# A change to a kernel

A Trainium2 kernel in raw Bass. Each change is traced through the code before it is run; then its result is given, and at the end why.

## The inputs

From the reference program:

~~~python
D_MODEL = 1024
BATCH = 1
SEQ = 512
DEPTH = 2
DEC_BATCH = 8
DEC_SEQ = 4
PAST_LEN = 4096
PAGE_SIZE = 128
MIX_WIDTH = D_MODEL
H_GLA = 4
DV_GLA = (MIX_WIDTH // 2) // H_GLA
DK_GLA = DV_GLA // 2
GATE_RANK = 16
GATE_TEMP = 16.0
H_RET = 4
DK_RET = (MIX_WIDTH // 2) // H_RET
DV_RET = DK_RET
D_FF = ((8 * D_MODEL // 3 + 127) // 128) * 128
CHUNK = 64
ROPE_BASE = 10000.0
EPS = 1e-6
PROJ_SIZES = (H_GLA * DK_GLA, H_GLA * DK_GLA, H_GLA * DV_GLA, H_GLA * DV_GLA, GATE_RANK,
              H_RET * DK_RET, H_RET * DK_RET, H_RET * DV_RET, H_RET * DV_RET)
PROJ_COLS = sum(PROJ_SIZES)
kernel_name = "hymba_gla_retnet_macaron_step"
_drawn_inputs = setup_inputs
def setup_inputs(seed: int = 0) -> dict:
    key = jax.random.key(seed)
    ks = jax.random.split(key, 16)
    f = jnp.float32
    nrm = lambda k, shape, s: jax.random.normal(k, shape, f) * s
    return {
        "x_prompt": nrm(ks[0], (BATCH, SEQ, D_MODEL), 1.0),
        "x_sample": nrm(ks[1], (DEC_BATCH, DEC_SEQ, D_MODEL), 1.0),
        "state_gla": nrm(ks[2], (DEPTH, DEC_BATCH, H_GLA, DK_GLA, DV_GLA), 2.0),
        "state_ret": nrm(ks[3], (DEPTH, DEC_BATCH, H_RET, DK_RET, DV_RET), 2.0),
        "norm_g": 1.0 + nrm(ks[4], (DEPTH, 6, D_MODEL), 0.05),
        "w1_gu": nrm(ks[5], (DEPTH, D_MODEL, 2 * D_FF), D_MODEL ** -0.5),
        "w1_down": nrm(ks[6], (DEPTH, D_FF, D_MODEL), D_FF ** -0.5),
        "w2_gu": nrm(ks[7], (DEPTH, D_MODEL, 2 * D_FF), D_MODEL ** -0.5),
        "w2_down": nrm(ks[8], (DEPTH, D_FF, D_MODEL), D_FF ** -0.5),
        "w_in": nrm(ks[9], (DEPTH, D_MODEL, PROJ_COLS), D_MODEL ** -0.5),
        "w_a2": nrm(ks[10], (DEPTH, GATE_RANK, H_GLA * DK_GLA), GATE_RANK ** -0.5),
        "b_a": nrm(ks[11], (DEPTH, H_GLA * DK_GLA), 0.1),
        "gn_gla": 1.0 + nrm(ks[12], (DEPTH, H_GLA * DV_GLA), 0.05),
        "gn_ret": 1.0 + nrm(ks[13], (DEPTH, H_RET * DV_RET), 0.05),
        "w_out": nrm(ks[14], (DEPTH, MIX_WIDTH, D_MODEL), MIX_WIDTH ** -0.5),
    }
def setup_inputs(seed=0):
    import zlib
    import numpy as np
    out = dict(_drawn_inputs(seed))
    spreads = {}
    factors = {}
    for name, (base, spread) in spreads.items():
        noise = np.random.default_rng([zlib.crc32(name.encode()), seed]).standard_normal(out[name].shape)
        drawn = base * np.exp(spread * noise) if base else spread * noise
        out[name] = __import__('jax').numpy.asarray(drawn.astype(out[name].dtype))
    for name, factor in factors.items():
        out[name] = (out[name] * factor).astype(out[name].dtype)
    return out
~~~

## The kernel

This version passes the check below. Parts that the changes do not touch are left out, as marked.

~~~python
from contextlib import ExitStack
import concourse.bass as bass
from concourse import mybir
F32 = mybir.dt.float32
F32R = mybir.dt.float32r
U8 = mybir.dt.uint8
ALU = mybir.AluOpType
ACT = mybir.ActivationFunctionType
AX = mybir.AxisListType
P = 128
EPS = 1e-6
LN_EXP = "natural_log_exp_and_others"
GATE_TEMP = 16.0
SPLIT_SLOTS = 4
UNITS = 4
UNIT_KT = 8
CH = 128
LEVELS = (64, 32, 16, 8, 4, 2, 1)
PLAIN_GROUPS = 3
TERM_INPUTS = (4, 5, 6, 0, 1, 2, 3)
C_ORDER = ("c11", "u2", "u3", "u4_c22", "c12", "c21")
# ... lines 22 to 34 left out
def trunk_kernel(nc, x_prompt, x_sample, state_gla, state_ret, norm_g, w1_gu, w1_down, w2_gu, w2_down,
                 w_in, w_a2, b_a, gn_gla, gn_ret, w_out, consts, masks,
                 y_prompt, y_sample, gla_p, ret_p, gla_s, ret_s, gammas):
    DEPTH, NS, HG, DKG, DV = state_gla.shape
# ... lines 39 to 41 left out
    TS = NS * DS
    T = TP + TS
    HALF = T // 2
    TA = 2 * CH
    TOK = (slice(0, TA), slice(TA, T))
    KD = D // P
    KP = KD // 2
    FF = w1_down.shape[1]
    KF = FF // P
    GR = w_a2.shape[1]
    NCH = TP // CH
    HA = HG + HR
    QT = HG * DKG // P
    NN = norm_g.shape[1]
    DOWN_KT = [(KF + UNITS - 1 - u) // UNITS for u in range(UNITS)]
    FULL_KT = [KD] * UNITS
    HELD_UNITS = (0, 1, 2)
    HELD = sum(DOWN_KT[u] for u in HELD_UNITS)
    cc, _ = const_layout(HR, T, TS, NS)
# ... lines 61 to 81 left out
    TILE0 = 2 * PLAIN_GROUPS
    NPAIR = KF - TILE0
    TH = T // 2
    KH = KD // 2
    NTERM = len(TERM_INPUTS)
    FIRST_HIGH = 4
    LATE = (NTERM - FIRST_HIGH) * KH
    AWAY0, AWAY1 = KF - LATE, KF - 1
    NAWAY = AWAY1 - AWAY0
    assert NPAIR % 2 == 0 and LATE == 12
# ... lines 92 to 96 left out
    SCORE_SLOT = {t + 1: s for t, s in PROD_SLOT.items() if s not in ("q", "k")}
    SCORE_SLOT.update({21: NL, 22: NL + 1})
    TAKE_SLOT = {t + 1: n for t, n in SCORE_SLOT.items()}
# ... lines 100 to 103 left out
    S = NCH
    QUADS = P // TS
    KR, KG = HR * P, QT * P
    IN_ORDER = (1, 2, 3, 0) + tuple(range(4, NIN))
# ... lines 108 to 118 left out
    UPDATE_ORDER = tuple(range(HG, HA)) + tuple(range(HG))
    with ExitStack() as ctx:
# ... lines 121 to 124 left out
        def sig(name, per_layer):
            return Signal(sem(name), per_layer)
        def overlay(*tensors):
            out = []
            with ExitStack() as place:
                for name, shape, dt in tensors:
                    out.append(place.enter_context(nc.sbuf_tensor(name, shape, dt)))
            return out
# ... lines 133 to 154 stand in the diff
        xs_hi, xs_lo = overlay(("xs_hi", [P, KD, T], F32R), ("xs_lo", [P, KD, T], F32R))
        y, = overlay(("y", [P, KD, T], F32))
        _, held = overlay(("ahead_of_held", [P, KD * T], F32), ("held", [P, HELD, 2, P], F32R))
        ret_state, gla_state, v_gla_s, v_split, k_split = overlay(
            ("ret_state", [P, HR, NS, DV], F32), ("gla_state", [P, QT, NS, DV], F32),
            ("v_gla_s", [TS, HG, P], F32), ("v_split", [P, HA, P], F32R),
            ("k_split", [P, HR * P + QT * P], F32R))
        _, v_spread, k_spread = overlay(
            ("ahead_of_spread", [P, (HR + QT) * NS * DV + HG * P], F32), ("v_spread", [P, HA, P], F32),
            ("k_spread", [P, HR + QT, P], F32))
        xb, = overlay(("xb", [P, NTERM, 2, KH, TH], F32R))
        sb("xs_place", [P, 2 * KD * T])
        h_lo, h_hi = overlay(("h_lo", [P, KF, T], F32R), ("h_hi", [P, KF, T], F32R))
        _, t_2 = overlay(("ahead_of_t_2", [P, (LATE + TILE0) * T], F32), ("t_2", [P, KH, TH], F32))
        _, xn = overlay(("ahead_of_xn", [P, (KF + 9) * T], F32), ("xn", [P, 4, KH, TH], F32))
        x_tok, vec_rows, mask_rows = overlay(("x_tok", [P, NCH + 1, D], F32), ("vec_rows", [P, P], F32),
                                             ("mask_rows", [P, masks.shape[1]], F32))
        y_tok, = overlay(("y_tok", [P, NCH + 1, D], F32))
        (qk_a, b_cum, e_buf, k_lvl, _, q_dec, k_dec, v_t, g_t, q_r, k_r, a_gla, a_gla_s, a_ret_s,
         w_a2_sb) = overlay(
# ... lines 175 to 184 left out
        v_tok, k_tok, a_ret, s_ret, o_tok, rms, v_ret_s = overlay(
# ... lines 186 to 190 left out
        v_rows, = overlay(("v_rows", [P, 2, HA, P], F32R))
        _, y_out, o_lo, o_hi = overlay(("ahead_of_v_t", [P, 7 * QT * T + QT * HALF], F32), ("y_out", [P, KD, T], F32),
                                       ("o_lo", [P, HA, T], F32R), ("o_hi", [P, HA, T], F32R))
        assert KD == HA == 2 * HR
        _, x_sq = overlay(("ahead_of_g_t", [P, (7 * QT + HA) * T + QT * HALF], F32), ("x_sq", [P, KD, T], F32))
        _, q_lvl = overlay(("ahead_of_g_t2", [P, (7 * QT + HA) * T + QT * HALF], F32), ("q_lvl", [P, QT, HALF], F32))
        _, w_third = overlay(("ahead_of_a_gla", [P, (7 * QT + 2 * HA + 2 * HR) * T + QT * HALF], F32),
                             ("w_third", [P, UNIT_KT, 2, P], F32R))
        _, w_fourth = overlay(("ahead_of_fourth", [P, 7 * QT * T + QT * HALF - 2 * UNIT_KT * P], F32),
                              ("w_fourth", [P, UNIT_KT, 2, P], F32R))
        sb("h_place", [P, 2 * KF * T])
# ... lines 202 to 206 left out
        ps = ctx.enter_context(nc.psum_tensor("ps", [P, 8, 512], F32))
# ... lines 208 to 211 left out
        def bank_part(bank, a):
            return ps[:, bank, 512 - TA:512] if a == 0 else ps[:, bank + 1, 0:T - TA]
# ... lines 214 to 219 left out
        term_hi = [w_hi[:, j] for j in range(SPLIT_SLOTS)] + [late_hi[:, 0], late_hi[:, 1], last_hi[:, :, :]]
        term_lo = [w_lo[:, j] for j in range(SPLIT_SLOTS)] + [late_lo[:, j] for j in range(NTERM - SPLIT_SLOTS)]
# ... lines 222 to 236 left out
        split_ready = [sem(f"split_ready{i}") for i in range(SPLIT_SLOTS)]
        split_used = [sem(f"split_used{i}") for i in range(SPLIT_SLOTS)]
# ... lines 239 to 252 left out
        y_scaled = sig("y_scaled", 3 * 2 * KP)
        gate_scaled, up_scaled = sig("gate_scaled", 2 * TILE0), sig("up_scaled", 2 * TILE0)
        gate_silu, h_prod = sig("gate_silu", 2 * TILE0), sig("h_prod", 2 * TILE0)
        xn_ready, t_ready = sig("xn_ready", 2 * KD), sig("t_ready", 2 * 4)
# ... lines 257 to 263 stand in the diff
        hh_ready, h_ready = sig("hh_ready", 2 * KF), sig("h_ready", 2 * KF)
        in_read = sig("in_read", NIN)
        z_ready, z_abs, z_min = sig("z_ready", 1), sig("z_abs", 1), sig("z_min", 1)
        z_exp, z_ln, log_gate, b_ready = sig("z_exp", 1), sig("z_ln", 1), sig("log_gate", 1), sig("b_ready", 1)
# ... lines 268 to 295 left out
        def wait(eng, signal, l, i):
            eng.wait_ge(signal.sem, signal.at(l, i))
# ... lines 298 to 301 left out
        UNIT_ORDER = tuple((u, half) for u in range(UNITS) for half in range(2))
        PAIR_ORDER = ((0, 0), (1, 0), (0, 1), (1, 1)) + UNIT_ORDER[4:]
        def wait_unit(eng, g, u):
            eng.wait_ge(split_used[split_slot(u, 1)], 2 * g + (u // 2 + 2))
        def plain_end(l, f):
# ... lines 307 to 326 stand in the diff
            if n:
                wait_done(eng, l, f, n - 1, j)
            elif j < SPLIT_SLOTS:
                eng.wait_ge(split_used[j], 2 * plain_end(l, f) + 1)
            elif (l, f) != (0, 0):
# ... lines 332 to 339 stand in the diff
            return t_2[:, :, :] if c_ == 6 else xn[:, {0: 0, 1: 1, 2: 3, 3: 2, 4: 0, 5: 2}[c_], :, :]
        def wait_away(eng, l, f, t):
            eng.wait_ge(sent_away, 16 * ((2 * l + f) * NAWAY + t - AWAY0 + 1))
        def wait_in_tile(eng, l, t):
            wait_unit(eng, l * GROUPS + (WIN + (t - 1) // UNITS), (t - 1) % UNITS)
# ... lines 345 to 350 left out
        def wait_x(eng, l, q, a, k):
            if l == 0 and q == 0:
                eng.wait_ge(x_ready.sem, a * (KP + 1) + k // 2 + 1)
            else:
                eng.wait_ge(x_ready.sem, X0 + (l * 3 + q - 1) * 2 * KP + a * KP + k // 2 + 1)
# ... lines 356 to 364 left out
        def ahead_of_wait(eng):
            eng.wait_ge(loaded, LOADS)
# ... lines 367 to 373 left out
        def _(sp):
            sp.dma_start(cst[:, :], consts[:, 0:TAB0]).then_inc(loaded, 16)
            for c_ in range(NCH // 2):
                sp.dma_start(x_tok[:, c_, :], x_prompt[0, c_ * P:(c_ + 1) * P, :]).then_inc(x_loaded[c_], 16)
            def unit(g, u, rows, kt):
                sp.wait_ge(split_ready[split_slot(u, 1)], 2 * g + (u // 2 + 1))
                sp.sem_inc(units_issued, 1)
                sp.dma_start(raw[:, u, 0:kt, :], rows.rearrange("(k p) m -> p k m", p=P)).then_inc(raw_ready[u], 16)
# ... lines 382 to 384 left out
                    unit(g, u, w[l, k0 * P:(k0 + kts[u]) * P, cols], kts[u])
                    k0 += kts[u]
            def load_next(l, f, n, e, w_gu, w_down):
                u = 2 * (n % 2) + e
# ... lines 389 to 396 stand in the diff
                if n < NPAIR:
                    col = (TILE0 + n) * P + e * FF
                    sp.dma_start(raw[:, u, :, :], w_gu[l, :, col:col + P].rearrange("(k p) m -> p k m", p=P))\
                        .then_inc(pair_loaded[u], 16)
                else:
                    k0 = sum(DOWN_KT[:u])
                    sp.dma_start(raw[:, u, 0:DOWN_KT[u], :],
                                 w_down[l, k0 * P:(k0 + DOWN_KT[u]) * P, 0:P].rearrange("(k p) m -> p k m", p=P))\
                        .then_inc(raw_ready[u], 16)
            def send_away(l, f, t):
                wait(sp, h_ready, l, f * KF + t)
                sp.dma_start(h_away[2 * l + f, :, t - AWAY0, :], low_away[:, :].bitcast(F32)).then_inc(sent_away, 16)
            def fetch(l, f, part):
                wait_done(sp, l, f, NPAIR - 1, part)
                t0, t1 = AWAY0 + part * KH, min(AWAY0 + (part + 1) * KH, AWAY1)
                wait_away(sp, l, f, t1 - 1)
                sp.dma_start(h_lo[:, t0 - AWAY0:t1 - AWAY0, :].bitcast(F32), h_away[2 * l + f, :, t0 - AWAY0:t1 - AWAY0, :])\
                    .then_inc(fetched[part], 16)
            def ffn(l, f, w_gu, w_down):
                with sp.Fori(0, PLAIN_GROUPS) as i:
# ... lines 417 to 422 left out
                for n in range(NPAIR):
                    load_next(l, f, n + 2, 1, w_gu, w_down)
                    if AWAY0 <= TILE0 + n - 1 < AWAY1:
                        send_away(l, f, TILE0 + n - 1)
                    if n + 3 < NPAIR + 2:
# ... lines 428 to 430 left out
                with sp.Fori(1, DOWN_GROUPS // 2) as m:
                    k_parts(l * GROUPS + DOWN[f] + m, w_down, l, bass.ds(m * P, P), DOWN_KT)
                if f == 0:
                    wait_done(sp, l, f, NPAIR - 1, 6)
                    sp.dma_start(tab[:, :], consts[:, TAB0:]).then_inc(tables_loaded, 16)
                with sp.Fori(DOWN_GROUPS // 2, DOWN_GROUPS) as m:
                    k_parts(l * GROUPS + DOWN[f] + m, w_down, l, bass.ds(m * P, P), DOWN_KT)
            for l in range(DEPTH):
                ffn(l, 0, w1_gu, w1_down)
                for j, (_, col) in enumerate(IN_GROUPS):
                    for u in range(UNITS):
                        unit(l * GROUPS + (WIN + j), u, w_in[l, :, col + u * P:col + (u + 1) * P], KD)
                for j in range(OUT_GROUPS):
                    for u in range(UNITS):
                        unit(l * GROUPS + (WOUT + j), u, w_out[l, :, j * (UNITS * P) + u * P:j * (UNITS * P) + (u + 1) * P], KD)
                    if j == 0:
                        sp.wait_ge(in_read.sem, l * NIN + NIN)
                        for h in range(HR):
                            sp.dma_start(ret_state[:, h, :, :], state_ret[l, :, h].rearrange("b k v -> k b v"))\
                                .then_inc(states_loaded, 16)
                        for q in range(QT):
                            sp.dma_start(gla_state[:, q, :, :], state_gla[l, :, 2 * q:2 * q + 2]
# ... lines 453 to 455 left out
            sp.wait_ge(y_copied, 4)
            sp.dma_start(y_rows[:, 0:2, :], y_tok[:, 0:2, :]).then_inc(stored, 16)
            sp.wait_ge(y_copied, 6)
            sp.dma_start(y_rows[:, 2:4, 0:W], y_tok[:, 2:4, 0:W]).then_inc(stored, 16)
            sp.wait_ge(y_copied_dve, 2)
            sp.dma_start(y_rows[:, 2:4, W:2 * W], y_tok[:, 2:4, W:2 * W]).then_inc(stored, 16)
            sp.wait_ge(y_copied, 7)
            sp.wait_ge(y_copied_dve, 3)
            sp.dma_start(y_sample.rearrange("b t d -> (b t) d"), y_tok[0:TS, NCH, :]).then_inc(stored, 16)
            sp.wait_ge(stored, 4 * 16)
        @block.gpsimd
        def _(pool):
            for s in range(SPLIT_SLOTS):
                pool.sem_inc(split_ready[s], 2)
            pool.wait_ge(loaded, LOADS)
            def group(g, kts, order=UNIT_ORDER, keep=(), own={}):
                for i, (u, half) in enumerate(order):
                    _, k0, n = half_units(kts[u])[half]
                    hi, lo = weight_place(u, half, k0, n, u in keep, own.get(u))
                    pool.wait_ge(hi_split, g * (2 * UNITS) + (i + 1))
                    pool.tensor_tensor(lo, raw[:, u, k0:k0 + n, :], hi.bitcast(F32), ALU.subtract)\
# ... lines 477 to 500 left out
            def term_low(l, f, n, j):
                wait_high(pool, l, f, n, j)
                pool.tensor_tensor(term_lo[j], term_source(n, j), term_hi[j].bitcast(F32), ALU.subtract)\
                    .then_inc(outer_ready.sem, 1)
            for l in range(DEPTH):
                for f in range(2):
# ... lines 507 to 515 stand in the diff
                    if f == 0:
                        wait(pool, a_high, l, 0)
                        pool.tensor_tensor(a_w[:, :, GR:2 * GR], a_raw[:, :, :], a_w[:, :, 0:GR].bitcast(F32),
                                           ALU.subtract).then_inc(a_split.sem, 1)
                        group(l * GROUPS + WIN, FULL_KT, own=THIRD_OWN)
# ... lines 521 to 527 left out
        def _(pe):
            for s in range(SPLIT_SLOTS):
# ... lines 530 to 532 left out
            def products(wh, wl, hi, lo, kx, bank, start, stop, parts=(0, 1), turn=0):
                for n, (w, v, k) in enumerate(((wh, hi, kx), (wh, lo, (kx + turn) % KF), (wl, hi, kx))):
                    for a in parts:
                        mm = pe.matmul(bank_part(bank, a), w, v[:, k, TOK[a]], start=(start and n == 0),
                                       stop=(stop and n == 2))
                return mm
            def unit(g, u, kt, hi, lo, k0, bank, first, last, before_k=None, halves=(0, 1), turn=0):
                for half, h0, n in half_units(kt):
# ... lines 541 to 544 left out
                    for k in range(n):
                        if before_k:
                            before_k(k0 + h0 + k)
                        mm = products(w_hi[:, s, k, :], w_lo[:, s, k, :], hi, lo, k0 + h0 + k, bank, first and h0 + k == 0,
                                      last and h0 + k == kt - 1, turn=turn)
                    mm.then_inc(split_used[s], 1)
            def keep_clock_up(n, bank):
                for _ in range(n):
                    pe.matmul(ps[:, bank, 0:2 * P], ones, cst[:, 0:2 * P], start=True, stop=True)
            def pre_stats(l, q):
                wait(pe, xsq_step, l, q * KP + KP - 1)
                for cols, place in STATS_PLACE:
                    mm = pe.matmul(place, ones, x_sq[:, 0, cols], start=True, stop=True)
                mm.then_inc(pre_sum.sem, 1)
# ... lines 559 to 564 stand in the diff
                    wait_term(pe, l, f, n, j)
                    if n == 0:
                        wait(pe, xb_ready, l, f * NTERM + j)
                        if j in (0, 4):
                            wait(pe, up_scaled, l, f * TILE0 + TILE0 - 2 + j // 4)
                    elif j == 0:
# ... lines 571 to 576 stand in the diff
                                           start=(k == 0 and m == 0), stop=(k == KH - 1 and m == 2))
                    mm.then_inc(term_done.sem, 1)
            def turn_inputs(j, a):
                for d in (2 * j, 2 * j + 1):
                    for c_ in range(2 * a, 2 * a + 2):
# ... lines 582 to 621 left out
            def ffn(l, f):
# ... lines 623 to 625 left out
                elif l == 0:
# ... lines 627 to 630 left out
                for i in range(1, PLAIN_GROUPS):
                    for par in range(2):
                        wait(pe, up_scaled, l, f * TILE0 + 2 * i + par - 2)
                        up_chunk(g0 + i, par)
                for n in range(NPAIR):
                    pair_terms(l, f, n)
                wait_c(pe, l, f, NPAIR - 1, "u4_c22")
                def wait_h(k):
                    if not AWAY0 <= k < AWAY1:
                        wait(pe, h_ready, l, f * KF + k)
                    elif (k - AWAY0) % KH == 0:
                        pe.wait_ge(fetched[(k - AWAY0) // KH], 16 * (2 * l + f + 1))
# ... lines 643 to 747 left out
            def turn(l, c_):
# ... lines 749 to 753 left out
                elif c_ == 1:
                    wait(pe, o_normed, l, 0)
                elif c_ == 2:
# ... lines 757 to 885 left out
            def step(l, kind, c_):
                if kind == "turn":
                    turn(l, c_)
                elif kind == "scores":
# ... lines 890 to 938 left out
            def last_out_tiles(l):
# ... lines 940 to 943 left out
                def part(u, a, half):
                    _, k0, n = half_units(KD)[half]
# ... lines 946 to 1017 left out
        def _(act):
# ... lines 1019 to 1031 left out
            def split_high(g, u, kts, halves_of=(0, 1), keep=False, own=None):
                for half in halves_of:
                    if half == 0:
                        act.wait_ge(raw_ready[u], g * 16 + 16)
                    _, k0, n = half_units(kts[u])[half]
                    if not keep and own is None:
                        act.wait_ge(split_used[split_slot(u, half)], 2 * g + (u // 2 + 1))
                    hi, _ = weight_place(u, half, k0, n, keep, own)
                    act.activation(hi, raw[:, u, k0:k0 + n, :], ACT.Copy).then_inc(hi_split, 1)
# ... lines 1041 to 1047 left out
            def pre_norm(l, q, first=0):
# ... lines 1049 to 1071 left out
                elif q == 1:
# ... lines 1073 to 1080 left out
            def plain_tile(l, f, t):
                wait(act, gate_scaled, l, f * TILE0 + t)
                act.activation(tmp[:, 0, :], tmp[:, 0, :], ACT.Silu).then_inc(gate_silu.sem, 1)
            def plain_high(l, f, t):
                wait(act, h_prod, l, f * TILE0 + t)
                act.activation(h_hi[:, t, :], tmp[:, 0, :], ACT.Copy).then_inc(hh_ready.sem, 1)
            def term_split(l, f, n, j):
                if j in (0, 1):
                    wait_pair(act, l, f, n, 2 * (n % 2))
                elif j == 6:
                    wait_pair(act, l, f, n, 2 * (n % 2) + 1)
                else:
                    wait_sum(act, l, f, n, {2: 2, 3: 1, 4: 3, 5: 4}[j])
                wait_slot(act, l, f, n, j)
                act.activation(term_hi[j], term_source(n, j), ACT.Copy).then_inc(term_high.sem, 1)
            def xb_split(l, f, c_):
                if c_ in (4, 5):
                    wait(act, xn_ready, l, f * KD + (KH - 1 if c_ == 4 else KD - 1))
                else:
                    if c_ != 2:
                        wait(act, t_ready, l, f * 4 + {6: 2, 0: 1, 1: 3, 3: 4}[c_] - 1)
                    if c_ != 6:
                        act.wait_ge(split_used[SPLIT_SLOTS - 1], 2 * plain_end(l, f) + 1)
                act.activation(xb[:, c_, 0], xb_source(c_), ACT.Copy).then_inc(xb_high.sem, 1)
            def keep(l, f, n):
                wait_done(act, l, f, n, 0)
                if n:
                    wait_c(act, l, f, n - 1, "u2")
                else:
                    wait(act, up_scaled, l, f * TILE0 + TILE0 - 1)
                act.activation(kept, ps[:, 0, 0:TH], ACT.Copy).then_inc(kept_ready.sem, 1)
            def silu_pair(l, f, n):
                wait_c(act, l, f, n, "c12")
                act.activation(tmp[:, 0, :], tmp[:, 0, :], ACT.Silu).then_inc(pair_silu.sem, 1)
            def pair_high(l, f, n):
                wait(act, h_made, l, f * NPAIR + n)
                act.activation(h_hi[:, TILE0 + n, :], tmp[:, 1, :], ACT.Copy).then_inc(hh_ready.sem, 1)
            def down_split(l, f, u, half):
                wait_done(act, l, f, NPAIR - 1, split_slot(u, half))
                split_high(l * GROUPS + DOWN[f], u, DOWN_KT, (half,))
            def pair_window(l, f, n):
                more = n + 1 < NPAIR
                if n:
                    term_split(l, f, n, 6)
                    pair_high(l, f, n - 1)
                    keep(l, f, n)
                else:
                    plain_tile(l, f, TILE0 - 1)
                    xb_split(l, f, 0)
                    keep(l, f, n)
                    term_split(l, f, 0, 3)
                    plain_high(l, f, TILE0 - 1)
# ... lines 1133 to 1146 stand in the diff
                for t in range(TILE0 - 1):
                    plain_tile(l, f, t)
                    plain_high(l, f, t)
                    if t == 2:
                        xb_split(l, f, 4)
                        xb_split(l, f, 5)
                    elif t == 3:
                        xb_split(l, f, 6)
# ... lines 1155 to 1161 stand in the diff
                pair_high(l, f, NPAIR - 1)
                for u in (2, 3):
                    split_high(l * GROUPS + DOWN[f], u, DOWN_KT)
            def first_units(l, q, units):
# ... lines 1166 to 1170 left out
            def split_before(l, q, g0, m):
# ... lines 1172 to 1174 left out
                elif m + 2 == KD - 1:
                    split_high(g0 + (m + 2) // UNITS, (m + 2) % UNITS, FULL_KT, (0,), own=w_fourth)
            def split_behind(l, q, g0, m):
# ... lines 1178 to 1181 left out
                elif m + 2 < KD - 1:
                    split_high(g0 + (m + 2) // UNITS, (m + 2) % UNITS, FULL_KT, own=w_third if m + 2 == KD - 2 else None)
                elif m + 2 < KD:
# ... lines 1185 to 1246 left out
            def act_step(l, kind, c_):
# ... lines 1248 to 1258 left out
                elif kind == "squares":
# ... lines 1260 to 1266 left out
                elif kind == "root":
# ... lines 1268 to 1281 left out
            def take_sample(l, part):
                wait(act, turned, l, S + part)
                bank = ps[:, BANK0[S] + part, :].rearrange("p (h v) -> p h v", v=DV)
                act.activation((v_gla_s, v_ret_s)[part][:, :, :], bank[0:TS], ACT.Copy)
                act.activation(v_split[:, HG * part:HG * part + HG, :], bank, ACT.Copy).then_inc(v_high.sem, 1)
# ... lines 1287 to 1308 left out
            def store_sample_state(l, i):
# ... lines 1310 to 1314 left out
                elif h % 2:
# ... lines 1316 to 1335 left out
            for l in range(DEPTH):
                pre_norm(l, 0, 4 if l else 0)
                up(l, 0)
# ... lines 1339 to 1397 left out
                up(l, 1)
# ... lines 1399 to 1408 left out
        def _(dve):
            def pre_low(l, q, a, k):
                wait(dve, xh_ready, l, (2 * q + a) * KD + k)
                dve.scalar_tensor_tensor(out=xs_lo[:, k, TOK[a]], in0=x[:, k, TOK[a]], scalar=gain(l, 2 * q, k),
                                         in1=xs_hi[:, k, TOK[a]].bitcast(F32), op0=ALU.mult, op1=ALU.subtract)\
                   .then_inc(xs_ready.sem, 1)
            def add_x_squares(l, q):
                for n, (to, frm, size, ready, step) in enumerate(((0, 2, 2, 1, None), (4, 6, 2, 3, None), (0, 4, 2, None, 1),
# ... lines 1417 to 1421 left out
                    dve.tensor_tensor(x_sq[:, to:to + size, :], x_sq[:, to:to + size, :], x_sq[:, frm:frm + size, :], ALU.add)\
                       .then_inc(xsq_step.sem, 1)
            def plain_scale(l, f, t):
# ... lines 1425 to 1428 left out
                dve.tensor_tensor(tmp[:, 1, :], pair(u), rstd_pre[:, :], ALU.mult).then_inc(up_scaled.sem, 1)
            def plain_product(l, f, t):
                wait(dve, gate_silu, l, f * TILE0 + t)
                wait(dve, up_scaled, l, f * TILE0 + t)
                dve.tensor_tensor(tmp[:, 0, :], tmp[:, 0, :], tmp[:, 1, :], ALU.mult).then_inc(h_prod.sem, 1)
            def plain_low(l, f, t):
                wait(dve, hh_ready, l, f * KF + t)
                dve.tensor_tensor(low_place(t), tmp[:, 0, :], h_hi[:, t, :].bitcast(F32), ALU.subtract)\
                   .then_inc(h_ready.sem, 1)
                wait(dve, h_ready, l, f * KF + t)
            def norm_inputs(l, f):
                for k in range(KD):
                    half = slice(2 * (k // KH), 2 * (k // KH) + 2)
                    dve.scalar_tensor_tensor(out=xn[:, half, k % KH, :], in0=x[:, k, :].rearrange("p (h t) -> p h t", h=2),
# ... lines 1443 to 1445 left out
            def xb_low(l, f, i):
                c_ = TERM_INPUTS[i]
                wait(dve, xb_high, l, f * NTERM + i)
                dve.tensor_tensor(xb[:, c_, 1], xb_source(c_), xb[:, c_, 0].bitcast(F32), ALU.subtract)\
                   .then_inc(xb_ready.sem, 1)
            def input_sum(l, f, i):
                if i == 1:
                    wait(dve, xn_ready, l, f * KD + KD - 1)
                    wait(dve, xb_ready, l, f * NTERM)
                    o = dve.tensor_tensor(xn[:, 0], xn[:, 1], xn[:, 0], ALU.subtract)
                elif i == 2:
                    wait(dve, t_ready, l, f * 4)
                    o = dve.tensor_tensor(t_2[:, :, :], xn[:, 3], xn[:, 0], ALU.subtract)
                elif i == 3:
                    o = dve.tensor_tensor(xn[:, 1], xn[:, 3], xn[:, 1], ALU.subtract)
                else:
                    wait(dve, t_ready, l, f * 4 + 1)
# ... lines 1463 to 1485 stand in the diff
                dve.tensor_tensor(term_lo[j], term_source(n, j), term_hi[j].bitcast(F32), ALU.subtract)\
                   .then_inc(inner_ready.sem, 1)
            def take_c(l, f, n, which):
                wait_done(dve, l, f, n, {"c11": 1, "u2": 2, "u3": 4, "u4_c22": 3, "c12": 5, "c21": 6}[which])
                if which == "c11":
                    wait(dve, kept_ready, l, f * NPAIR + n)
                    o = dve.tensor_tensor(tmp[:, 0, 0:TH], ps[:, 1, 0:TH], kept, ALU.add)
                elif which == "u2":
                    o = dve.tensor_tensor(u_2, ps[:, 2, 0:TH], kept, ALU.add)
                elif which == "u3":
                    wait_c(dve, l, f, n, "u2")
                    o = dve.tensor_tensor(u_3, ps[:, 4, 0:TH], u_2, ALU.add)
                elif which == "u4_c22":
                    wait_c(dve, l, f, n, "u3")
                    o = dve.tensor_tensor(tmp[:, :, TH:T], ps[:, 3:4, 0:TH].broadcast_to([P, 2, TH]),
                                          acc[:, :].rearrange("p (u t) -> p u t", u=2), ALU.add)
                elif which == "c12":
                    wait_c(dve, l, f, n, "u4_c22")
                    o = dve.tensor_tensor(tmp[:, 0, TH:T], ps[:, 5, 0:TH], tmp[:, 0, TH:T], ALU.add)
                else:
                    o = dve.tensor_tensor(tmp[:, 1, 0:TH], ps[:, 6, 0:TH], u_3, ALU.add)
                o.then_inc(c_ready.sem, 1)
            def pair_product(l, f, n):
                wait_c(dve, l, f, n, "c21")
                wait(dve, pair_silu, l, f * NPAIR + n)
                dve.tensor_tensor(tmp[:, 1, :], tmp[:, 1, :], tmp[:, 0, :], ALU.mult).then_inc(h_made.sem, 1)
            def pair_low(l, f, n):
                t = TILE0 + n
                wait(dve, hh_ready, l, f * KF + t)
                wait(dve, h_made, l, f * NPAIR + n)
                if t < AWAY0 or t == AWAY1:
                    if t == AWAY1:
                        wait_done(dve, l, f, NPAIR - 1, 2)
                    place = low_place(t)
                else:
                    if t > AWAY0:
                        wait_away(dve, l, f, t - 1)
                    place = low_away[:, :]
                dve.tensor_tensor(place, tmp[:, 1, :], h_hi[:, t, :].bitcast(F32), ALU.subtract).then_inc(h_ready.sem, 1)
            def pair_window(l, f, n):
# ... lines 1526 to 1538 stand in the diff
                    plain_product(l, f, TILE0 - 1)
                    xb_low(l, f, 3)
                    term_low(l, f, 0, 3)
                    plain_low(l, f, TILE0 - 1)
                    xb_low(l, f, 4)
# ... lines 1544 to 1565 stand in the diff
                          3: lambda: (xb_low(l, f, 2), input_sum(l, f, 3), input_sum(l, f, 4))}
                for t in range(TILE0 - 1):
                    plain_scale(l, f, t)
                    plain_product(l, f, t)
                    plain_low(l, f, t)
                    if t in behind:
# ... lines 1572 to 1581 stand in the diff
                pair_product(l, f, NPAIR - 1)
                pair_low(l, f, NPAIR - 1)
            def add_squares(l, q, m):
                if m == 0 or m == KD - 1:
                    return
# ... lines 1587 to 1590 left out
                dve.tensor_tensor(acc[:, cols], sq[:, 0, :] if m == 1 else acc[:, cols], sq[:, m % 2, cols], ALU.add)\
                   .then_inc(acc_step.sem, 1)
            def residual(l, q, pre=None):
# ... lines 1594 to 1596 left out
                for a in range(2):
# ... lines 1598 to 1603 left out
                    def add_y(j):
                        wait(dve, y_scaled, l, (2 * q + a) * KP + j)
                        xj = x[:, 2 * j:2 * j + 2, TOK[a]]
                        dve.tensor_tensor(xj, xj, y_buf(q)[:, 2 * j:2 * j + 2, TOK[a]], ALU.add).then_inc(x_ready.sem, 1)
# ... lines 1608 to 1634 left out
            def rotate(l, n):
# ... lines 1636 to 1642 left out
                dve.tensor_tensor(buf[:, n % HR, :], buf[:, n % HR, :], tmp[:, 1, :], ALU.add).then_inc(rotated.sem, 1)
            def by_block(buf, w, m):
                return buf[:, :, 0:w].rearrange("p q (n h m) -> p q n h m", h=2, m=m)
            def exponents(l, s):
                if s == "q":
                    return
                wait(dve, prod_ready, l, STEPS.index(s) - 1)
                if s == "k":
                    for t0, w, m in ((0, TP, CH), (TP, TS, DS)):
                        b = b_cum[:, :, t0:t0 + w].rearrange("p q (n m) -> p q n m", m=m)
                        e = e_buf[:, :, t0:t0 + w].rearrange("p q (n m) -> p q n m", m=m)
                        o = dve.tensor_tensor(e, b[:, :, :, m - 1:m].broadcast_to([P, QT, w // m, m]), b, ALU.subtract)
# ... lines 1655 to 1660 left out
                dve.tensor_tensor(e[:, :, :, 0, :], ref, b[:, :, :, 0, :], ALU.subtract)
                dve.tensor_tensor(e[:, :, :, 1, :], b[:, :, :, 1, :], ref, ALU.subtract).then_inc(diff_ready.sem, 1)
            def products(l, s):
                queries, keys = qk_a[:, 0:QT, :], qk_a[:, QT:2 * QT, :]
                j = STEPS.index(s)
# ... lines 1666 to 1670 left out
                elif s == "k":
# ... lines 1672 to 1683 left out
            def take_scores(l, n):
# ... lines 1685 to 1688 left out
                for p in range(2):
# ... lines 1690 to 1705 left out
                    elif n == NL:
# ... lines 1707 to 1724 left out
            def low_values(l, part):
                wait(dve, v_high, l, part)
                low, heads = slice(P // 2, P), slice(HG * part, HG * part + HG)
                dve.tensor_tensor(v_split[low, heads, :], ps[low, BANK0[S] + part, :].rearrange("p (h v) -> p h v", v=DV),
                                  v_split[low, heads, :].bitcast(F32), ALU.subtract).then_inc(v_low.sem, 1)
            def low_keys(l):
                wait(dve, k_high, l, 0)
                for at in (TS, 3 * TS):
                    low = slice(at, at + TS)
                    dve.tensor_tensor(k_split[low, 0:KR], tmp[low, 0, 0:KR], k_split[low, 0:KR].bitcast(F32), ALU.subtract)
                    o = dve.tensor_tensor(k_split[low, KR:KR + KG], ps[low, BANK0[S] + 3, 0:KG],
                                          k_split[low, KR:KR + KG].bitcast(F32), ALU.subtract)
# ... lines 1737 to 1752 left out
            def update_states(l, c_):
# ... lines 1754 to 1759 left out
                for q in range(QT):
                    delta = ps[:, b0 + 3, (QT + q) * DV:(QT + q + 1) * DV]
                    for p in range(2):
# ... lines 1763 to 1765 left out
                        else:
                            dve.scalar_tensor_tensor(out=s_gla[rows, new, p, q, :], in0=s_gla[rows, old, p, q, :],
                                                     scalar=chunk_decay[rows, q, c_:c_ + 1], in1=delta[rows],
                                                     op0=ALU.mult, op1=ALU.add)
                for h in range(HR):
# ... lines 1771 to 1773 left out
                    else:
                        o = dve.scalar_tensor_tensor(out=s_ret[:, new, h, :], in0=s_ret[:, old, h, :],
                                                     scalar=gammas[h] ** CH, in1=delta, op0=ALU.mult, op1=ALU.add)
                o.then_inc(state_ready.sem, 1)
            def sum_squares(l, c_):
# ... lines 1779 to 1781 left out
                if c_ == S:
                    dve.tensor_reduce(rms[:, 0, 0:2], sq[:, 0, 0:2 * DV].rearrange("p (a v) -> p a v", v=DV), AX.X,
                                      ALU.add).then_inc(o_ms.sem, 1)
                    return
                dve.tensor_reduce(rms[:, 0, :], sq[:, :, 0:4 * DV].rearrange("p a (h v) -> p a h v", v=DV), AX.X,
                                  ALU.add).then_inc(o_ms.sem, 1)
# ... lines 1788 to 1822 left out
            def low_outputs(l, part):
                for h in range(HA):
                    wait(dve, oh_ready, l, part * HA + h)
                    dve.scalar_tensor_tensor(out=o_lo[:, h, CONV[part]], in0=v_t[:, h, CONV[part]], scalar=head_gain(l, h),
                                             in1=o_hi[:, h, CONV[part]].bitcast(F32), op0=ALU.mult, op1=ALU.subtract)\
                       .then_inc(ol_ready.sem, 1)
            def mask_values(l, i):
# ... lines 1830 to 1832 left out
                elif i == 0:
# ... lines 1834 to 1837 left out
            def update_sample_state(l, i):
# ... lines 1839 to 1841 left out
                if h < HG:
                    rows, q = slice(h % 2 * DKG, (h % 2 + 1) * DKG), h // 2
                    for b in range(NS):
                        o = dve.scalar_tensor_tensor(out=gla_state[rows, q, b, :], in0=gla_state[rows, q, b, :],
                                                     scalar=chunk_decay[rows, q, NCH + b:NCH + b + 1],
                                                     in1=delta[rows, b // 4, b % 4 * DV:(b % 4 + 1) * DV],
                                                     op0=ALU.mult, op1=ALU.add)
# ... lines 1849 to 1993 left out
def _tables(np, HR, DKR, TP, NS, DS):
    TS = NS * DS
    T = TP + TS
# ... lines 1997 to 2031 left out
    return tab, np.concatenate(parts, 1).astype(np.float32), [float(g) for g in gam]
def kernel(**inputs):
# ... lines 2034 to 2040 left out
    DEPTH, NS, HG, DKG, DV = given["state_gla"].shape
# ... lines 2042 to 2055 left out
~~~

## The check

Each version is built for the chip and then run in the instruction-level simulator with its race detector on. The run must end, and the outputs must be finite and agree with the reference within bounds. A version can fail by a data race, a semaphore race, a deadlock, NaN or inf, wrong values, a read of memory that it has not written, or a refusal by the build. The simulator fills memory that was never written with NaN and refuses most reads of bytes that still belong to an earlier tile.

## Change 1, to the kernel above

~~~diff
--- before.py
+++ after.py
@@ -133,22 +133,20 @@
         x = sb("x", [P, KD, T])
         raw = sb("raw", [P, UNITS, UNIT_KT, P])
         w_hi = sb("w_hi", [P, SPLIT_SLOTS, UNIT_KT // 2, P], F32R)
-        sums_early, = overlay(("sums_early", [P, SPLIT_SLOTS, KH, P], F32))
         w_lo = sb("w_lo", [P, SPLIT_SLOTS, UNIT_KT // 2, P], F32R)
         TAB0 = cc["cos"][0]
         cst = sb("cst", [P, TAB0])
-        _, sums_late = overlay(("ahead_of_sums_late", [P, 2, KH, P], F32), ("sums_late", [P, 3, KH, P], F32))
         late_hi, late_lo = overlay(("late_hi", [P, 2, KH, P], F32R), ("late_lo", [P, 3, KH, P], F32R))
         tab = sb("tab", [P, consts.shape[1] - TAB0])
         msk = sb("msk", [P, masks.shape[1]], U8)
         rstd_pre = sb("rstd_pre", [P, T])
         acc = sb("acc", [P, T])
-        low_away, sum_4 = overlay(("low_away", [P, T], F32R), ("sum_4", [P, KH, P], F32))
+        low_away, = overlay(("low_away", [P, T], F32R))
         sq = sb("sq", [P, 2, T])
         tmp = sb("tmp", [P, 2, T])
         vecs = sb("vecs", [P, NV])
         chunk_decay = sb("chunk_decay", [P, QT, NCH + NS])
-        last_hi, sum_1 = overlay(("last_hi", [P, KH, P], F32R), ("sum_1", [P, KH, P], F32))
+        last_hi, = overlay(("last_hi", [P, KH, P], F32R))
         s_gla = sb("s_gla", [P, 2, 2, QT, DV])
         a_raw = sb("a_raw", [P, KD, GR])
         a_w = sb("a_w", [P, KD, 2 * GR], F32R)
@@ -257,7 +255,7 @@
         xb_high, xb_ready = sig("xb_high", 2 * NTERM), sig("xb_ready", 2 * NTERM)
         pair_loaded = [sem(f"pair_loaded{u}") for u in range(UNITS)]
         sum_ready, term_high, term_done = sig("sum_ready", 2 * NPAIR * 4), sig("term_high", 2 * NPAIR * NTERM), sig("term_done", 2 * NPAIR * NTERM)
-        outer_ready, inner_ready = sig("outer_ready", 2 * NPAIR * 2), sig("inner_ready", 2 * NPAIR * 5)
+        outer_ready, inner_ready = sig("outer_ready", 2 * (3 * NPAIR - 1)), sig("inner_ready", 2 * (4 * NPAIR + 1))
         kept_ready, c_ready = sig("kept_ready", 2 * NPAIR), sig("c_ready", 2 * NPAIR * len(C_ORDER))
         pair_silu, h_made = sig("pair_silu", 2 * NPAIR), sig("h_made", 2 * NPAIR)
         sent_away, fetched = sem("sent_away"), [sem(f"fetched{i}") for i in range(3)]
@@ -307,20 +305,26 @@
             return l * GROUPS + UP[f] + PLAIN_GROUPS
         def wait_pair(eng, l, f, n, u):
             eng.wait_ge(pair_loaded[u], 16 * ((2 * l + f) * (NPAIR // 2) + n // 2 + 1))
-        HIGH_ORDER = ((4, 6, 0, 1, 2, 5, 3), (0, 1, 2, 3, 4, 5, 6))
-        INNER_ORDER = ((4, 6, 2, 3, 5), (2, 3, 4, 5, 6))
-        SUM_ORDER = ((1, 3, 2, 4), (1, 2, 4, 3))
+        HIGH_ORDER = ((4, 6, 0, 1, 5, 2, 3), (0, 1, 2, 3, 4, 5, 6))
+        DVE_LOWS = ((0, 4), (0, 6), (0, 5), (0, 2), (0, 3)) + tuple((n, j) for n in range(1, NPAIR) for j in (2, 3, 4, 5))
+        POOL_LOWS = ((0, 0), (0, 1), (1, 0), (1, 1)) + tuple(
+            (m, j) for n in range(1, NPAIR) for m, j in ((n, 6), (n + 1, 0), (n + 1, 1)) if m < NPAIR)
+        SUM_ORDER = (1, 3, 2, 4)
+        SUM_TERM = {1: 3, 2: 2, 3: 4, 4: 5}
+        SUM_BANK = ({1: 3, 2: 2, 3: 1, 4: 0}, {1: 3, 2: 2, 3: 7, 4: 5}, {1: 6, 2: 5, 3: 7, 4: 1})
+        def sum_place(n, i):
+            return ps[:, SUM_BANK[min(n, 2)][i], :].rearrange("p (k m) -> p k m", k=KH)
         def wait_high(eng, l, f, n, j):
             wait(eng, term_high, l, (f * NPAIR + n) * NTERM + HIGH_ORDER[n > 0].index(j))
         def wait_done(eng, l, f, n, j):
             wait(eng, term_done, l, (f * NPAIR + n) * NTERM + j)
         def wait_term(eng, l, f, n, j):
-            if j < 2:
-                wait(eng, outer_ready, l, (f * NPAIR + n) * 2 + j)
+            if (n, j) in POOL_LOWS:
+                wait(eng, outer_ready, l, f * len(POOL_LOWS) + POOL_LOWS.index((n, j)))
             else:
-                wait(eng, inner_ready, l, (f * NPAIR + n) * 5 + INNER_ORDER[n > 0].index(j))
+                wait(eng, inner_ready, l, f * len(DVE_LOWS) + DVE_LOWS.index((n, j)))
         def wait_sum(eng, l, f, n, i):
-            wait(eng, sum_ready, l, (f * NPAIR + n) * 4 + SUM_ORDER[n > 0].index(i))
+            wait(eng, sum_ready, l, (f * NPAIR + n) * 4 + SUM_ORDER.index(i))
         def wait_c(eng, l, f, n, which):
             wait(eng, c_ready, l, (f * NPAIR + n) * len(C_ORDER) + C_ORDER.index(which))
         def wait_slot(eng, l, f, n, j):
@@ -332,8 +336,10 @@
                 wait_done(eng, l, f - 1, NPAIR - 1, j)
         def term_source(n, j):
             gate, up = 2 * (n % 2), 2 * (n % 2) + 1
-            return {0: raw[:, gate, 0:KH, :], 1: raw[:, gate, KH:KD, :], 2: sums_early[:, 2], 3: sum_1[:, :, :],
-                    4: sums_late[:, 0], 5: sum_4[:, :, :], 6: raw[:, up, KH:KD, :]}[j]
+            for i, term in SUM_TERM.items():
+                if term == j:
+                    return sum_place(n, i)
+            return {0: raw[:, gate, 0:KH, :], 1: raw[:, gate, KH:KD, :], 6: raw[:, up, KH:KD, :]}[j]
         def low_place(t):
             return h_lo[:, (t + LATE) % KF, :]
         def xb_source(c_):
@@ -389,8 +395,7 @@
                 if n < 2:
                     sp.wait_ge(split_ready[split_slot(u, 1)], 2 * plain_end(l, f) + (u // 2 + 1))
                 elif e == 0:
-                    for i in (3, 4):
-                        wait_sum(sp, l, f, n - 2, i)
+                    wait_sum(sp, l, f, n - 2, 4)
                     wait_term(sp, l, f, n - 2, 1)
                 else:
                     wait_term(sp, l, f, n - 2, 6)
@@ -507,9 +512,10 @@
                     group(l * GROUPS + UP[f], FULL_KT, UNIT_ORDER if l or f else PAIR_ORDER, own=THIRD_OWN)
                     with pool.Fori(1, PLAIN_GROUPS) as i:
                         group(l * GROUPS + UP[f] + i, FULL_KT)
-                    for n in range(NPAIR):
-                        term_low(l, f, n, 0)
-                        term_low(l, f, n, 1)
+                    for n, j in POOL_LOWS:
+                        if j == 6:
+                            wait(pool, h_ready, l, f * KF + TILE0 + n - 1)
+                        term_low(l, f, n, j)
                     with pool.Fori(0, DOWN_GROUPS - 1) as i:
                         group(l * GROUPS + DOWN[f] + i, DOWN_KT)
                     group(l * GROUPS + DOWN[f] + KD - 1, DOWN_KT, keep=HELD_UNITS)
@@ -559,6 +565,10 @@
             def up_chunk(g, par):
                 for j in range(2):
                     unit(g, 2 * par + j, KD, xs_hi, xs_lo, 0, 4 * par + 2 * j, True, True)
+            def late_sums(n, j):
+                return [(m, SUM_TERM[i]) for m in (n, n + 1) if m < NPAIR
+                        for i, bank in SUM_BANK[min(m, 2)].items()
+                        if bank == j and (m == n and SUM_TERM[i] > j and n != 1 or m == n + 1 and m >= 2 and j >= 5)]
             def pair_terms(l, f, n):
                 i = f * NPAIR + n
                 for j, c_ in enumerate(TERM_INPUTS):
@@ -571,6 +581,8 @@
                         wait(pe, kept_ready, l, i - 1)
                     else:
                         wait_c(pe, l, f, n - 1, ("c11", "u2", "u4_c22", "u3", "c12", "c21")[j - 1])
+                    for m, t in late_sums(n, j):
+                        wait_term(pe, l, f, m, t)
                     for k in range(KH):
                         for m, (w, part) in enumerate(((term_hi, 0), (term_hi, 1), (term_lo, 0))):
                             mm = pe.matmul(ps[:, j, 0:TH], w[j][:, k, :], xb[:, c_, part, k, :],
@@ -1133,14 +1145,12 @@
                     for c_ in (1, 2, 3):
                         xb_split(l, f, c_)
                 if more:
-                    for j in range(5):
+                    for j in range(6):
                         term_split(l, f, n + 1, j)
                 else:
                     for u, half in UNIT_ORDER[0:4]:
                         down_split(l, f, u, half)
                 silu_pair(l, f, n)
-                if more:
-                    term_split(l, f, n + 1, 5)
             def up(l, f):
                 act.preload_act_table(ACT.Silu)
                 g = l * GROUPS + UP[f]
@@ -1155,7 +1165,7 @@
                     if t < TILE0 - 2:
                         for u in ((1,) if t == 0 else (2 * (t % 2), 2 * (t % 2) + 1)):
                             split_high(g + t // 2 + 1, u, FULL_KT)
-                for j in (4, 6, 0, 1, 2, 5):
+                for j in (4, 6, 0, 1, 5, 2):
                     term_split(l, f, 0, j)
                 for n in range(NPAIR):
                     pair_window(l, f, n)
@@ -1463,23 +1473,34 @@
                     wait(dve, xb_ready, l, f * NTERM + 1)
                     o = dve.tensor_tensor(xn[:, 2], xn[:, 2], t_2[:, :, :], ALU.subtract)
                 o.then_inc(t_ready.sem, 1)
+            def wait_place_read(l, f, n, i):
+                if n == 0 or (n, i) == (1, 3):
+                    wait(dve, up_scaled, l, f * TILE0 + TILE0 - 2 + n)
+                elif n == 1:
+                    wait_c(dve, l, f, 0, {1: "u4_c22", 2: "u2", 4: "c12"}[i])
+                elif i == 3:
+                    wait_term(dve, l, f, n - 1, 4)
+                else:
+                    m, which = {1: (n - 2, "c21"), 2: (n - 2, "c12"), 4: (n - 1, "c11")}[i]
+                    wait_c(dve, l, f, m, which)
+                    if (n, i) == (2, 2):
+                        wait_term(dve, l, f, 1, 5)
             def term_sum(l, f, n, i):
                 gate, up_ = 2 * (n % 2), 2 * (n % 2) + 1
                 wait_pair(dve, l, f, n, gate)
                 wait_pair(dve, l, f, n, up_)
+                wait_place_read(l, f, n, i)
                 a11, a12, a21, a22 = raw[:, gate, 0:KH, :], raw[:, gate, KH:KD, :], raw[:, up_, 0:KH, :], raw[:, up_, KH:KD, :]
                 if i == 1:
-                    o = dve.tensor_tensor(sum_1[:, :, :], a21, a22, ALU.add)
+                    o = dve.tensor_tensor(sum_place(n, 1), a21, a22, ALU.add)
                 elif i == 2:
                     wait_sum(dve, l, f, n, 1)
-                    wait_slot(dve, l, f, n, 2)
-                    o = dve.tensor_tensor(sums_early[:, 2], sum_1[:, :, :], a11, ALU.subtract)
+                    o = dve.tensor_tensor(sum_place(n, 2), sum_place(n, 1), a11, ALU.subtract)
                 elif i == 3:
-                    wait_slot(dve, l, f, n, 4)
-                    o = dve.tensor_tensor(sums_late[:, 0], a11, a21, ALU.subtract)
+                    o = dve.tensor_tensor(sum_place(n, 3), a11, a21, ALU.subtract)
                 else:
                     wait_sum(dve, l, f, n, 2)
-                    o = dve.tensor_tensor(sum_4[:, :, :], a12, sums_early[:, 2], ALU.subtract)
+                    o = dve.tensor_tensor(sum_place(n, 4), a12, sum_place(n, 2), ALU.subtract)
                 o.then_inc(sum_ready.sem, 1)
             def term_low(l, f, n, j):
                 wait_high(dve, l, f, n, j)
@@ -1526,13 +1547,26 @@
                 more = n + 1 < NPAIR
                 if n:
                     take_c(l, f, n - 1, "c21")
-                    term_low(l, f, n, 6)
                     pair_product(l, f, n - 1)
                     if more:
                         term_sum(l, f, n + 1, 1)
+                        term_sum(l, f, n + 1, 3)
                     pair_low(l, f, n - 1)
                     take_c(l, f, n, "c11")
+                    if more:
+                        term_sum(l, f, n + 1, 2)
+                        term_sum(l, f, n + 1, 4)
                     take_c(l, f, n, "u2")
+                    if more:
+                        term_low(l, f, n + 1, 2)
+                        term_low(l, f, n + 1, 3)
+                    take_c(l, f, n, "u3")
+                    take_c(l, f, n, "u4_c22")
+                    if more:
+                        term_low(l, f, n + 1, 4)
+                    take_c(l, f, n, "c12")
+                    if more:
+                        term_low(l, f, n + 1, 5)
                 else:
                     plain_scale(l, f, TILE0 - 1)
                     term_low(l, f, 0, 2)
@@ -1544,22 +1578,15 @@
                     take_c(l, f, n, "c11")
                     xb_low(l, f, 5)
                     take_c(l, f, n, "u2")
-                    term_low(l, f, 0, 5)
                     xb_low(l, f, 6)
-                    term_sum(l, f, 1, 1)
-                if more:
-                    term_sum(l, f, n + 1, 2)
-                    term_sum(l, f, n + 1, 4)
-                    term_low(l, f, n + 1, 2)
-                take_c(l, f, n, "u3")
-                take_c(l, f, n, "u4_c22")
-                if more:
-                    term_sum(l, f, n + 1, 3)
-                    term_low(l, f, n + 1, 3)
-                take_c(l, f, n, "c12")
-                if more:
-                    term_low(l, f, n + 1, 4)
-                    term_low(l, f, n + 1, 5)
+                    take_c(l, f, n, "u3")
+                    take_c(l, f, n, "u4_c22")
+                    for i in (1, 3, 2):
+                        term_sum(l, f, 1, i)
+                    take_c(l, f, n, "c12")
+                    term_sum(l, f, 1, 4)
+                    for j in (2, 3, 4, 5):
+                        term_low(l, f, 1, j)
             def up(l, f):
                 behind = {1: lambda: norm_inputs(l, f),
                           2: lambda: (xb_low(l, f, 0), xb_low(l, f, 1), input_sum(l, f, 1), input_sum(l, f, 2)),
@@ -1572,10 +1599,10 @@
                         behind[t]()
                 term_sum(l, f, 0, 1)
                 term_sum(l, f, 0, 3)
-                term_low(l, f, 0, 4)
-                term_low(l, f, 0, 6)
                 term_sum(l, f, 0, 2)
                 term_sum(l, f, 0, 4)
+                for j in (4, 6, 5):
+                    term_low(l, f, 0, j)
                 for n in range(NPAIR):
                     pair_window(l, f, n)
                 take_c(l, f, NPAIR - 1, "c21")
~~~

### Trace

1. The hunks in order.
 - Buffers: `sums_early`, `sums_late`, `sum_4`, `sum_1` go. `low_away` and `last_hi` stand alone.
 - Signals: `outer_ready` has 2*(3*NPAIR-1) per layer, `inner_ready` 2*(4*NPAIR+1).
 - Tables: new `HIGH_ORDER`, `DVE_LOWS`, `POOL_LOWS`, `SUM_ORDER` (1,3,2,4), and `SUM_BANK`, which puts sums in PSUM banks.
 - `term_source` for j 2..5 now reads PSUM.
 - SP: `load_next` waits for sum 4 only.
 - Pool: it takes low 6 for n>=1, behind an `h_ready` wait.
 - PE: `late_sums` waits are added before each term.
 - ACT: split 5 moves before `silu_pair`. For pair 0 the order is 4,6,0,1,5,2.
 - DVE: `wait_place_read` is added, `wait_slot` is removed from the sums, and the windows are reordered.

2. Operands. A sum is [P, KH, P] = 4*128 fp32 = 2048 bytes, exactly one bank. `sum_place(n,1) - a11` and `a12 - sum_place(n,2)` have one PSUM input each, and outputs are fp32. DVE lows read one PSUM and one SBUF tensor. Pool lows are j 0, 1 and 6, all from `raw`, so GpSimd never meets PSUM.

3. Counts. POOL_LOWS has 4 + 3*(NPAIR-1) - 2 = 3*NPAIR-1 entries. DVE_LOWS has 5 + 4*(NPAIR-1) = 4*NPAIR+1. Both match the signals. DVE emits (0,4),(0,6),(0,5) in `up`, (0,2),(0,3) in window 0, then 2,3,4,5 of pair n+1 in each window: the list order. ACT emits 4,6,0,1,5,2, then 3, and later 0..5 followed by 6 in the next window, matching `HIGH_ORDER`. Sums are emitted 1,3,2,4 everywhere.

4. Pair 0 places: banks 3,2,1,0. The last plain tile in banks 0-3 is TILE0-2, and `wait(dve, up_scaled, ..., TILE0 - 2 + n)` covers its read. Before PE writes bank 0, `late_sums(0,0)` gives (0,5). Before bank 1 it gives (0,4). Banks 2 and 3 are covered by `wait_term` of (0,2) and (0,3). Each low follows its high, so both readers have finished.

5. Pair 1 places: banks 3,2,7,5. Sum 1 waits for "u4_c22" (bank 3), sum 2 for "u2" (bank 2), sum 4 for "c12" (bank 5). Bank 7 was last read by tile TILE0-1, whose `up_scaled` is awaited. Terms 2, 3 and 5 wait for their own lows. This case holds against PE.

6. Pairs from 2: banks 6,5,7,1. For n=2, sum 1 waits c21(0), sum 3 waits low (1,4), sum 2 waits c12(0) and low (1,5), since bank 5 held sum 4 of pair 1. Sum 4 waits c11(1). PE term (1,5) waits low (2,2), term (1,6) waits low (2,3), and term (2,1) waits low (2,5). Is the wait from (1,5) forward to (2,2) a cycle? Low (2,2) needs high (2,2), which needs done(1,2) and sum (2,2), which needs done(1,1). Low (2,3) needs done(1,3). DVE issues both before `take_c(..., "u3")`, so nothing there needs term (1,5). At n = NPAIR-1, m = NPAIR is filtered. There is no cycle.

7. Raw reuse. For e==0, sum 4 is last in order, so it covers sums 2 and 3; low 1 covers the Pool reads. For e==1, the Pool low 6 no longer follows DVE sums by queue order. The added `wait(pool, h_ready, ..., TILE0 + n - 1)` is met by `pair_low(n-1)` in window n, after sums 1 and 3 of pair n in window n-1. Pair 0 keeps low 6 on DVE, behind sum 4. Closed by the `h_ready` line.

8. SP cycle? Iteration n waits (n,6), which needs `pair_low(n-1)`, which waits for tile TILE0+n-2 to be sent. SP sends that in iteration n-1, before its later `load_next`. The chain moves forward only. `silu_pair` behind split (1,5) needs sum (1,4), which follows c12(0) on DVE and needs nothing from that silu.

9. Removed `wait_slot` on DVE: it guarded SBUF places that the sums no longer use. The term slots are still guarded by ACT's `wait_slot(act, l, f, n, j)` before the high, and lows follow the high.

10. Two engines on one bank, reads included. The Trainium skill's PSUM page says ScalarE read with VectorE read on one bank and quadrant also raises `PSUM_COLLISION` and returns wrong data. Sum 1's bank: DVE reads it for sum 2, and ACT reads it for split 3. Split 3 follows split 2, which waited for sum 2, so this is ordered. Sum 2's bank: DVE reads it for sum 4, and ACT reads it for split 2. In pair 0, split 5 precedes split 2 and waits for sum 4: ordered.

11. For pair 1 the ACT order is 0,1,2,3,4,5. Split (1,2) waits `wait_sum(... 2)` and done(0,2) only. DVE does `term_sum(l, f, 1, 2)`, `take_c(..., "c12")`, `term_sum(l, f, 1, 4)`, and the last reads bank 2. Split (1,2) may read bank 2 at that moment. Does anything order them? Sum 4 waits for sum 2, c12 and the loads, not for high (1,2). Split 2 does not wait for index 3 of `sum_ready`. Nothing printed orders them.

12. A middle trip, pair 5 in window 4: DVE runs sum (5,2) into bank 5, then sum (5,4) reading bank 5 back to back. ACT split (5,2) waits done(4,2) and sum (5,2). The 512-element reads can coincide, so the pattern repeats in every later pair. Before the change, both reads were of `sums_early[:, 2]` in SBUF, where ACT and DVE share no port. Bytes are only read by both, so a detector that looks solely for a write in the pair would not object; the values would then be right.

13. Other cross-engine pairs: DVE low after ACT high on each bank is awaited. `keep` reads bank 0, which DVE uses only for sum (0,4), finished before term (0,0). Bank use in the left-out lines cannot be judged.

14. Weighing. Counts, slots, write-read orders and progress all hold. The one gap is the unordered ACT and DVE access to the bank of sum 2 in every pair from 1, a bank conflict by the hardware's rule. Whether the check counts two reads decides the result. The forecast is a race report on that bank, with a pass the close alternative.

Verdict before the run: it fails with a data race (chance of passing: 46 in 100).

### Result

The version failed with a data race.

~~~text
PsumBankConflict: PSUM bank conflict (core 0): DVE READ(ps) and the earlier Activation READ(ps) both use PSUM bank 2, partitions 0-31, and nothing orders them: the earlier instruction is Activation instruction #92 and engine DVE is only synchronized with Activation instructions through #89.
Prior Instruction I-20177 : ACT Activation wait:S[term_done]>=3 out=[dt.float32r@w_hi_set+1024:[[2048, 128], [1, 512]]] in=[dt.float32@ps_set+1024:[[4096, 128], [1, 512]], 0, 1, 0] func=ActivationFunctionType.Copy  update:S[term_high]++1
Current Instruction I-24312 : DVE TensorTensor wait:S[sum_ready]>=7 out=[dt.float32@ps_set+2560:[[4096, 128], [1, 512]]] in=[dt.float32@raw_set+2560:[[4096, 128], [1, 512]], dt.float32@ps_set+1024:[[4096, 128], [1, 512]]] op=AluOpType.subtract  update:S[sum_ready]++1
~~~

## Trying a fix

Step 11 found it: the Activation at ps offset 1024 (bank 2, `term_done` >= 3) is split (1,2), and the DVE subtract into offset 2560 (`sum_ready` >= 7) is sum (1,4). Split 2 must wait for sum 4, which cures step 12's pairs too.

~~~diff
--- before.py
+++ after.py
@@ -1103,5 +1103,5 @@
                     wait_pair(act, l, f, n, 2 * (n % 2) + 1)
                 else:
-                    wait_sum(act, l, f, n, {2: 2, 3: 1, 4: 3, 5: 4}[j])
+                    wait_sum(act, l, f, n, {2: 4, 3: 1, 4: 3, 5: 4}[j])
                 wait_slot(act, l, f, n, j)
                 act.activation(term_hi[j], term_source(n, j), ACT.Copy).then_inc(term_high.sem, 1)
~~~

Sum 4 is the last DVE sum of a pair, so split 2 now follows every DVE sum that reads its bank, and split 3 stays behind it. The risk is a cycle: sum (1,4) follows c12(0), and later sums follow c11(n-1). Those need `keep`, `xb_split` and lows issued before split 2, so none appears. No count or space changes. What remains is a second bank conflict hidden by the first, perhaps involving left-out lines. Chance of passing: 86 in 100.

The patched version passed the check.

The run confirms that the patched version passes the whole check, and no cycle showed; it was not run on a chip. The patch cures the fault by ordering split 2 behind sum 4. It gives up an overlap: split (1,2), and splits (1,3) and (1,4) behind it, now wait until after c12(0), as split (1,5) already did. For pairs from 1, sum 4 could instead wait for high 2, an order that was not run; in pair 0 that would close a cycle through split 5.

## Why change 1 failed

The rule that decides the case is the one that step 10 takes from the Trainium skill's PSUM page: ScalarE and VectorE reads of one bank and quadrant at the same time raise `PSUM_COLLISION` and mostly return wrong data. A chip is harmed when the two reads overlap; that overlap was not run. Before the change sum 2 stood in SBUF, in `sums_early[:, 2]`, so its two readers shared no bank and needed no order.

The trace in hindsight. The forecast of a race was right, and step 11 decided it. Steps 2 and 3 hold in their counts: 2048 bytes per sum, 3*NPAIR-1 and 4*NPAIR+1 entries.

Step 13 goes too far with "which DVE uses only for sum (0,4)": `up_chunk` with par 0 and j 0 also fills bank 0, and `plain_scale` on DVE reads it through `pair(u - 1)`; the definition of `pair` is left out. The `up_scaled` wait covers those reads, so no fault follows. Step 2 is also too broad in "DVE lows read one PSUM and one SBUF tensor": low (0,6), which is in `DVE_LOWS`, takes its source from `raw`, so both its inputs are in SBUF, which is harmless here.

The doubt in step 14, whether two reads count, is settled: the check reports a read against a read. The report names pair 1 only, so it does not show step 12's pair 5; the patched version ran to the end with the later pairs ordered.

To carry over. When an intermediate moves from SBUF to PSUM, list every access to its bank by TensorE, ScalarE and VectorE, and find what orders each pair of accesses by two different engines that share a 32-partition quadrant, reads against reads included.
